# Normalised hybrid attention block with index selection, gating, output projection and residual

A Trainium2 kernel in raw Bass, and a series of changes to it. Each change is traced through the code, then its result is given.

The kernel streams weight blocks through a four-slot ring: SyncE loads `w_raw`, ScalarE writes the rounded part `w_hi`, VectorE writes the remainder `w_lo`, and TensorE runs three matmuls per tile into one half of `acc`, chosen by `g % 2`. The semaphores `w_landed`, `hi_done`, `lo_done` and `mm_done` order one ring slot, and `acc_out` frees an accumulator half. Between weight units, attention scores, softmax and value products run through the four `aux` banks, with GpSimd preparing queries. The gated result is transposed, split again and multiplied by the output weights. VectorE adds the residual, ScalarE squares `z` into `zsq`, and a final root-mean-square scale is applied to `z_gain` before the stores.

## The inputs

The reference program's inputs, by name, type and shape:

~~~text
x: float32 [1, 256, 2048]
norm_gain: float32 [1, 2048]
w_in: float32 [1, 2048, 9296]
rel_bias: float32 [1, 8, 257]
w_out: float32 [1, 2048, 2048]
final_gain: float32 [2048]
~~~

## The kernel

This version passes the check below. Parts that the changes do not touch are left out, as marked.

~~~python
import concourse.bass as bass
from concourse import mybir
from contextlib import ExitStack
P = 128
D = 2048
T = 256
TM = T // P
KT = D // P
CB = 512
HD = 128
HEADS = 8
CHUNK = 64
MAX_REL = 128
IDX_H, IDX_D = 16, 64
TOP = 64
EPS = 1e-6
NARROW = IDX_D + IDX_H
QK_SCALE = HD ** -0.5
IDX_SCALE = IDX_H ** -0.5 * IDX_D ** -0.5
BIG = 1e30
MASKED = -1e30
NOT_ADMITTED = -1e38
TAKEN = -3e38
G_QI, G_QB, G_KB, G_V, G_QKA, G_GATE, G_OUT, G_END = 0, 2, 4, 6, 10, 14, 18, 22
UK = 2
UNITS = KT // UK
RING = 4
AHEAD = RING
def hybrid_block(nc, xT, x, norm_gain, w_blocks, w_narrow, rel_bias, wo_blocks, final_gain, out):
    f32 = mybir.dt.float32
    f32r = mybir.dt.float32r
    ALU = mybir.AluOpType
    ACT = mybir.ActivationFunctionType
    AX = mybir.AxisListType
    ds = bass.ds
    with ExitStack() as ctx:
        def sb(name, shape, dt=f32):
            return ctx.enter_context(nc.sbuf_tensor(name, shape, dt))
        def pb(name, shape):
            return ctx.enter_context(nc.psum_tensor(name, shape, f32))
        def sem(name):
            return ctx.enter_context(nc.semaphore(name))
        w_raw = sb("w_raw", [P, RING, UK * CB])
        w_hi = sb("w_hi", [P, RING, UK, CB], f32r)
        w_lo = sb("w_lo", [P, RING, UK, CB], f32r)
        nw_raw = sb("nw_raw", [P, KT * NARROW])
        nw_hi = sb("nw_hi", [P, KT, NARROW], f32r)
        nw_lo = sb("nw_lo", [P, KT, NARROW], f32r)
        a_hi = sb("a_hi", [P, KT, T], f32r)
        a_lo = sb("a_lo", [P, KT, T], f32r)
        v = sb("v", [P, 4, TM, CB])
        x_nat = v[:, :, :, :].rearrange("p b m c -> p (b m c)").rearrange("p (m d) -> p m d", m=TM)
        o = sb("o", [P, 4, TM, CB])
        z_gain = o[:, :, :, :].rearrange("p b m c -> p (b m c)").rearrange("p (m d) -> p m d", m=TM)
        qk = sb("qk", [P, 8, 2 * T])
        qiT = sb("qiT", [P, 4, 2 * T])
# ... lines 57 to 71 left out
        dist0 = sb("dist0", [P, P])
        bias = sb("bias", [P, HEADS, T])
        bias_ext = sb("bias_ext", [HEADS, 3 * P])
        bias_row = sb("bias_row", [HEADS, 2 * MAX_REL + 1])
        neg_slope = sb("neg_slope", [P, HEADS])
        qscale = sb("qscale", [P, 1])
        ones = sb("ones", [P, 1])
        p1 = sb("p1", [P, 2, T])
        p0 = sb("p0", [P, 2, P])
        pT1 = sb("pT1", [P, 2, 2, P])
        pT0 = sb("pT0", [P, 2, P])
        neg_max = sb("neg_max", [P, 2, 2])
        p_sum = sb("p_sum", [P, 2, 2])
        p_inv = sb("p_inv", [P, 2, 2])
        t_gate = sb("t_gate", [P, TM, CB])
        z = sb("z", [P, TM, CB])
        ident = sb("ident", [P, P])
        gain = sb("gain", [P, KT])
        fgain = sb("fgain", [P, D])
        ssq = sb("ssq", [P, TM])
        rstd = sb("rstd", [P, TM])
        half_rstd = sb("half_rstd", [P, TM])
        zsq = sb("zsq", [P, TM, 4])
        zpart = sb("zpart", [P, TM])
        zrstd = sb("zrstd", [P, TM])
        xT_land = qk[:, :, :].rearrange("p c t -> p (c t)").rearrange("p (k t) -> p k t", k=KT)
        acc = pb("acc", [P, 4 * CB])
        aux = [pb(f"aux{i}", [P, CB]) for i in range(4)]
        w_landed = [sem(f"w_landed{s}") for s in range(RING)]
        hi_done = sem("hi_done")
        lo_done = sem("lo_done")
        mm_done = sem("mm_done")
        first_landed = sem("first_landed")
        xT_landed = [sem(f"xT_landed{c}") for c in range(UNITS)]
        nw_landed = sem("nw_landed")
        gain_landed = sem("gain_landed")
        row_landed = sem("row_landed")
        fgain_landed = sem("fgain_landed")
        ext_ready = sem("ext_ready")
        ext_stored = sem("ext_stored")
        bias_landed = sem("bias_landed")
        res_landed = sem("res_landed")
        out_landed = sem("out_landed")
        cleared = sem("cleared")
        patterned = sem("patterned")
# ... lines 117 to 124 left out
        ssq_done = sem("ssq_done")
        var_done = sem("var_done")
        std_done = sem("std_done")
        rstd_done = sem("rstd_done")
# ... lines 129 to 141 left out
        pen_step = sem("pen_step")
        bias_masked = sem("bias_masked")
        scored = sem("scored")
        biased = sem("biased")
        max_done = sem("max_done")
        exp_done = sem("exp_done")
        inv_done = sem("inv_done")
        pt_done = sem("pt_done")
        pv_done = sem("pv_done")
        o_out = sem("o_out")
        tanh_done = sem("tanh_done")
        y_done = sem("y_done")
        ytr_done = sem("ytr_done")
        yhi_done = sem("yhi_done")
        ylo_done = sem("ylo_done")
        zsq_done = sem("zsq_done")
        zg_done = sem("zg_done")
        tail_done = sem("tail_done")
        part_sum = sem("part_sum")
        part_var = sem("part_var")
        fin_std = sem("fin_std")
        fin_rstd = sem("fin_rstd")
        scalar_scaled = sem("scalar_scaled")
        vector_scaled = sem("vector_scaled")
        bias_dram = nc.dram_tensor("bias_dram", (P, HEADS, T), f32, kind="Internal").ap()
        AUX01_INDEX, AUX01_PAIRS, AUX01_Y = 2, 10, 18
        AUX23_BLOCKS, AUX23_B, AUX23_A, AUX23_Y = 0, 6, 14, 18
        HALF = CHUNK
        def flat(t):
            return t.rearrange("p a b -> p (a b)")
        v_flat = v[:, :, :, :].rearrange("p b m c -> p (b m c)")
        o_flat = o[:, :, :, :].rearrange("p b m c -> p (b m c)")
        qnow_flat = flat(q_now[:, :, :])
        nhi_flat, nlo_flat = flat(nw_hi[:, :, :]), flat(nw_lo[:, :, :])
        ki_hi, ki_lo = nhi_flat[:, 0:2 * T], nlo_flat[:, 0:2 * T]
        qi_hi, qi_lo = nhi_flat[:, 2 * T:4 * T], nlo_flat[:, 2 * T:4 * T]
        sq_sum, sq_x = o_flat[:, 0:UK * T], o_flat[:, UK * T:2 * UK * T]
        PAIR = 2 * HD
        VECTOR_PARTS = ((0, slice(0, D // 2)), (0, slice(D // 2, D)), (1, slice(0, CB)), (1, slice(2 * CB, D)))
        SCALAR_PART = slice(CB, 2 * CB)
        def place(pair, m):
            return (pair // 2) * (TM * CB) + (pair % 2) * PAIR + m * CB
        block = ctx.enter_context(nc.Block())
        @block.sync
        def _(sp):
            def load(u, src):
                sp.dma_start(w_raw[:, u % RING, :], src).then_inc(w_landed[u % RING], 16)
            sp.dma_start(gain[:, :], norm_gain).then_inc(gain_landed, 16)
            sp.dma_start(xT_land[:, 0, :], xT[:, 0, :]).then_inc(first_landed, 16)
            sp.dma_start(w_raw[:, 0, 0:CB], w_blocks[0, 0, :, 0:CB]).then_inc(first_landed, 16)
            sp.dma_start(xT_land[:, 1, :], xT[:, 1, :]).then_inc(xT_landed[0], 16)
            sp.dma_start(w_raw[:, 0, CB:2 * CB], w_blocks[0, 0, :, CB:2 * CB]).then_inc(w_landed[0], 16)
            for u in range(1, UNITS):
                k = slice(UK * u, UK * u + UK)
                sp.dma_start(xT_land[:, k, :], xT[:, k, :]).then_inc(xT_landed[u], 16)
                if u >= RING:
                    sp.wait_ge(lo_done, u - RING + 1)
                load(u, w_blocks[0, u, :, :])
            sp.dma_start(nw_raw[:, :], w_narrow).then_inc(nw_landed, 16)
            with sp.Fori(1, G_OUT) as g:
                for u in range(UNITS):
                    sp.wait_ge(lo_done, g * UNITS + (u - RING + 1))
                    load(u, w_blocks[ds(g, 1), u, :, :].rearrange("o p c -> (o p) c"))
            with sp.Fori(G_OUT, G_END) as g:
                for u in range(UNITS):
                    sp.wait_ge(lo_done, g * UNITS + (u - RING + 1))
                    load(u, wo_blocks[ds(g - G_OUT, 1), u, :, :].rearrange("o p c -> (o p) c"))
            for n, (m, c) in enumerate(VECTOR_PARTS):
                sp.wait_ge(vector_scaled, n + 1)
                sp.dma_start(out[m * P:m * P + P, c], z_gain[:, m, c]).then_inc(out_landed, 16)
            sp.wait_ge(out_landed, 16 * (len(VECTOR_PARTS) + 1))
        @block.gpsimd
        def _(pool):
            pool.dma_start(bias_row[:, :], rel_bias).then_inc(row_landed, 16)
            nc.gpsimd.memset(ki_bd[:, :, :], 0.0).then_inc(cleared, 1)
            nc.gpsimd.memset(ident[:, :], 0.0).then_inc(cleared, 1)
            nc.gpsimd.memset(ones[:, :], 1.0).then_inc(cleared, 1)
            nc.gpsimd.memset(qscale[:, :], QK_SCALE).then_inc(cleared, 1)
            for h in range(HEADS):
                nc.gpsimd.memset(neg_slope[:, h:h + 1], -(2.0 ** (-8.0 * (h + 1) / HEADS))).then_inc(cleared, 1)
            pool.wait_ge(cleared, 4 + HEADS)
            nc.gpsimd.affine_select(out=ident[:, :], in_=ident[:, :], compare_op=ALU.not_equal, fill=1.0,
                                    base=0, pattern=[[-1, P]], channel_multiplier=1).then_inc(patterned, 1)
            nc.gpsimd.iota(dist[:, :], pattern=[[-1, T]], base=P, channel_multiplier=1,
                           allow_small_or_imprecise_dtypes=True).then_inc(patterned, 1)
            pool.wait_ge(first_landed, 32)
            for u in range(UNITS):
                pool.wait_ge(xT_landed[u], 16)
                x_u = flat(xT_land[:, UK * u:UK * u + UK, :])
                if u == 0:
                    nc.gpsimd.tensor_tensor(sq_sum, x_u, x_u, ALU.mult).then_inc(sq_step, 1)
                    continue
                pool.wait_ge(sq_step, 2 * u - 1)
                nc.gpsimd.tensor_tensor(sq_x, x_u, x_u, ALU.mult).then_inc(sq_step, 1)
                pool.wait_ge(sq_step, 2 * u)
                nc.gpsimd.tensor_tensor(sq_sum, sq_sum, sq_x, ALU.add).then_inc(sq_step, 1)
            def split_q(i):
                pool.wait_ge(aux_read[2], AUX23_BLOCKS + 1 + i // 2)
                pool.wait_ge(aux_read[3], AUX23_BLOCKS + 1 + i // 2)
                chunk = qiT[:, i, :]
                nc.gpsimd.tensor_tensor(qi_hi, chunk, ones[:, :].broadcast_to((P, 2 * T)),
                                        ALU.mult).then_inc(qhi_done, 1)
                pool.wait_ge(qhi_done, i + 1)
                nc.gpsimd.tensor_tensor(qi_lo, chunk, qi_hi.bitcast(f32), ALU.subtract).then_inc(qnow_ready, 1)
# ... lines 246 to 254 left out
            pool.wait_ge(ext_stored, 16)
            pool.dma_start(bias[:, :, :], bias_dram).then_inc(bias_landed, 16)
            pool.dma_start(fgain[:, :], final_gain.partition_broadcast(P)).then_inc(fgain_landed, 16)
            def scaled(chunk):
                nc.gpsimd.tensor_tensor(qnow_flat, flat(qk[:, ds(chunk, 1), :]),
                                        qscale[:, :].broadcast_to((P, 2 * T)), ALU.mult).then_inc(qnow_ready, 1)
            pool.wait_ge(iscored, 2 * 4)
            pool.wait_ge(aux_read[2], AUX23_B)
# ... lines 263 to 275 left out
        def _(pe):
            def mm3(dst, k, m, hi, lo, start, stop):
                t = slice(m * P, m * P + P)
                nc.tensor.matmul(dst, a_hi[:, k, t], hi, start=start, stop=False)
                nc.tensor.matmul(dst, a_hi[:, k, t], lo, start=False, stop=False)
                return nc.tensor.matmul(dst, a_lo[:, k, t], hi, start=False, stop=stop)
            def unit(g, u):
                if u == 0 and not (isinstance(g, int) and g < 2):
                    pe.wait_ge(acc_out[0], g - 1)
                    pe.wait_ge(acc_out[1], g - 1)
                pe.wait_ge(lo_done, g * UNITS + (u + 1))
                for kk in range(UK):
                    k = u * UK + kk
                    for m in range(TM):
                        dst = acc[:, ds((g % 2) * (TM * CB) + m * CB, CB)]
                        last = mm3(dst, k, m, w_hi[:, u % RING, kk, :], w_lo[:, u % RING, kk, :],
                                   k == 0, k == KT - 1)
                last.then_inc(mm_done, 1)
            def transposes(tb, g, used):
                pe.wait_ge(acc_out[0], g + 1)
                pe.wait_ge(acc_out[1], g + 1)
                for half in range(2):
                    if used is not None:
                        pe.wait_ge(aux_read[2 + half], used)
                    for h in range(2):
                        for m in range(TM):
                            c = (2 * half + h) * HD
                            last = nc.tensor.transpose(aux[2 + half][:, h * T + m * P:h * T + m * P + P],
                                                       stage[:, m, c:c + HD], ident[:, :])
                    last.then_inc(tr_done, 1)
# ... lines 306 to 338 left out
            pe.wait_ge(aux_read[0], 1)
            pe.wait_ge(var_done, 1)
            for m in range(TM):
                last = nc.tensor.transpose(aux[1][:, m * P:m * P + NARROW], narrow[:, m * P:m * P + P],
# ... lines 343 to 354 left out
                def index_pair(c):
                    pe.wait_ge(klo_done, 1)
                    pe.wait_ge(qnow_ready, i + 1)
                    pe.wait_ge(aux_read[0], 2 * i + (AUX01_INDEX + c))
                    pe.wait_ge(aux_read[1], 2 * i + (AUX01_INDEX + c))
                    for n, (q, k) in enumerate(((qi_hi, ki_hi), (qi_hi, ki_lo), (qi_lo, ki_hi))):
                        nc.tensor.matmul(aux[0][:, :], q[:, c * T + P:c * T + T], k, start=(n == 0), stop=(n == 2))
                    for n, (q, k) in enumerate(((qi_hi, ki_hi), (qi_hi, ki_lo), (qi_lo, ki_hi))):
                        last = nc.tensor.matmul(aux[1][:, 0:2 * P], q[:, c * T:c * T + P],
                                                k.rearrange("p (h t) -> p h t", h=2)[:, :, 0:P],
                                                start=(n == 0), stop=(n == 2))
                    last.then_inc(iscored, 1)
# ... lines 367 to 381 left out
            def score_pair(pair, k_chunk):
                pe.wait_ge(qnow_ready, pair + 5)
                pe.wait_ge(aux_read[0], pair + AUX01_PAIRS)
                pe.wait_ge(aux_read[1], pair + AUX01_PAIRS)
                for h in range(2):
                    nc.tensor.matmul(aux[0][:, h * T:h * T + T], q_now[:, h, P:T],
                                     flat(qk[:, ds(k_chunk, 1), h * T:h * T + T]), start=True, stop=True)
                for h in range(2):
                    last = nc.tensor.matmul(aux[1][:, h * P:h * P + P], q_now[:, h, 0:P],
                                            flat(qk[:, ds(k_chunk, 1), h * T:h * T + P]), start=True, stop=True)
                last.then_inc(scored, 1)
            def transpose_pair(pair, used2):
                pe.wait_ge(exp_done, pair + 1)
                pe.wait_ge(aux_read[2], used2)
                for h in range(2):
                    for kt in range(TM):
                        c = (2 * h + kt) * P
                        nc.tensor.transpose(aux[2][:, c:c + P], p1[:, h, kt * P:kt * P + P], ident[:, :])
                for h in range(2):
                    last = nc.tensor.transpose(aux[1][:, h * P:h * P + P], p0[:, h, :], ident[:, :])
                last.then_inc(pt_done, 1)
            def value_pair(pair, used2, used3):
# ... lines 404 to 406 left out
                for h in range(2):
                    for kt in range(TM):
                        nc.tensor.matmul(aux[3][:, h * HD:h * HD + HD], pT1[:, h, kt, :],
                                         v_flat[:, ds(place(pair, kt) + h * HD, HD)],
                                         start=(kt == 0), stop=(kt == TM - 1))
                for h in range(2):
                    last = nc.tensor.matmul(aux[3][:, (2 + h) * HD:(3 + h) * HD], pT0[:, h, :],
                                            v_flat[:, ds(place(pair, 0) + h * HD, HD)], start=True, stop=True)
                last.then_inc(pv_done, 1)
            with pe.Fori(0, 4) as i:
# ... lines 417 to 427 left out
                unit(g + 1, 1)
                transposes(None, g, used + 1)
            def gate_block(g, i):
                used = i + AUX23_A
                unit(g, 2)
                pe.wait_ge(aux_read[2], (i // 2) * 2 + (AUX23_B + 6))
                pe.wait_ge(aux_read[3], (i // 2) * 2 + (AUX23_B + 6))
                score_pair(i + 4, i + 4)
                for u in (3, 4, 5):
                    unit(g, u)
                transpose_pair(i + 4, used)
                unit(g, 6)
                value_pair(i + 4, used, used)
                unit(g, 7)
# ... lines 442 to 446 left out
            def y_transposes(q):
                pe.wait_ge(y_done, 2 * (q // 2) + 2)
                if q < 4:
                    pe.wait_ge(aux_read[q], AUX01_Y if q < 2 else AUX23_Y)
                else:
                    pe.wait_ge(ylo_done, q - 3)
                for kk in range(UK):
                    for m in range(TM):
                        c = (q % 2) * PAIR + kk * HD
                        last = nc.tensor.transpose(aux[q % 4][:, kk * T + m * P:kk * T + m * P + P],
                                                   o[:, q // 2, m, c:c + HD], ident[:, :])
                last.then_inc(ytr_done, 1)
            for q in range(4):
                y_transposes(q)
            for u in range(UNITS):
                pe.wait_ge(ylo_done, u + 1)
                unit(G_OUT, u)
                if u < 4:
                    y_transposes(u + 4)
            with pe.Fori(G_OUT + 1, G_END - 1) as g:
                for u in range(UNITS):
                    unit(g, u)
            g = G_END - 1
            for u in range(UNITS - RING):
                unit(g, u)
            for m in range(TM):
                for u in range(UNITS - RING, UNITS):
                    pe.wait_ge(lo_done, g * UNITS + (u + 1))
                    for kk in range(UK):
                        k = u * UK + kk
                        bank = ((g % 2) * TM + m) * CB
                        last = mm3(acc[:, bank:bank + CB], k, m, w_hi[:, u % RING, kk, :], w_lo[:, u % RING, kk, :],
                                   False, k == KT - 1)
                last.then_inc(tail_done, 1)
        @block.scalar
        def _(act):
            def split_hi(g, c):
                u = c % UNITS
                s = u % RING
                act.wait_ge(w_landed[s], g * (16 * UNITS // RING) + 16 * (c // RING + 1))
                if not (isinstance(g, int) and g * UNITS + c < RING):
                    act.wait_ge(mm_done, g * UNITS + (c - RING + 1))
                nc.scalar.activation(flat(w_hi[:, s, :, :]), w_raw[:, s, :], ACT.Copy).then_inc(hi_done, 1)
            def block_out(g, dst, tr=None):
                act.wait_ge(mm_done, g * UNITS + UNITS)
                if tr is not None:
                    act.wait_ge(tr_done, tr)
                nc.scalar.activation(dst, acc[:, ds((g % 2) * (TM * CB), CB)], ACT.Copy,
                                     scale=rstd[:, 0:1]).then_inc(acc_out[0], 1)
            def first_half_out(tb, dst):
                act.wait_ge(tr_done, 2 * tb + 1)
                nc.scalar.activation(dst, aux[2][:, :], ACT.Copy).then_inc(aux_read[2], 1)
            nc.scalar.preload_act_table(ACT.Exp)
            act.wait_ge(gain_landed, 16)
            def a_part(k):
                nc.scalar.activation(a_hi[:, k, :], xT_land[:, k, :], ACT.Copy,
                                     scale=gain[:, k:k + 1]).then_inc(ahi_done, 1)
            act.wait_ge(first_landed, 32)
            a_part(0)
            nc.scalar.activation(w_hi[:, 0, 0, :], w_raw[:, 0, 0:CB], ACT.Copy).then_inc(first_hi, 1)
            act.wait_ge(xT_landed[0], 16)
            a_part(1)
            act.wait_ge(w_landed[0], 16)
            nc.scalar.activation(w_hi[:, 0, 1, :], w_raw[:, 0, CB:2 * CB], ACT.Copy).then_inc(hi_done, 1)
            for u in range(1, UNITS):
                act.wait_ge(xT_landed[u], 16)
                for k in range(UK * u, UK * u + UK):
                    a_part(k)
                split_hi(0, u)
            nc.scalar.preload_act_table(ACT.Sqrt)
            for c in (8, 9, 10):
                split_hi(0, c)
            act.wait_ge(nw_landed, 16)
            nc.scalar.activation(flat(nw_hi[:, :, :]), nw_raw[:, :], ACT.Copy).then_inc(nhi_done, 1)
            act.wait_ge(var_done, 1)
            nc.scalar.activation(rstd[:, :], ssq[:, :], ACT.Sqrt).then_inc(std_done, 1)
            for c in (11, 12):
                split_hi(0, c)
# ... lines 525 to 533 left out
            act.wait_ge(narrow_done, 1)
            nc.scalar.activation(narrow[:, :], aux[0][0:NARROW, 0:T], ACT.Copy).then_inc(aux_read[0], 1)
            split_hi(0, 18)
            act.wait_ge(aux_read[0], 2)
            nc.scalar.activation(ki_hi, flat(ki_bd[:, :, :]), ACT.Copy).then_inc(khi_done, 1)
            split_hi(0, 19)
            block_out(1, stage[:, 0, :], 2)
# ... lines 541 to 545 left out
                def index_relu(c):
                    act.wait_ge(iscored, 2 * i + (c + 1))
                    act.wait_ge(isum_done, 2 * i + (c + 1))
                    nc.scalar.activation(flat(relu1[:, :, :]), aux[0][:, :], ACT.Relu).then_inc(aux_read[0], 1)
                    nc.scalar.activation(flat(relu0[:, :, :]), aux[1][:, 0:2 * P],
                                         ACT.Relu).then_inc(aux_read[1], 1)
# ... lines 552 to 569 left out
            def exps(pair):
                for t, p in enumerate((p1, p0)):
                    act.wait_ge(max_done, 2 * pair + (t + 1))
                    for h in range(2):
                        last = nc.scalar.activation(p[:, h, :], p[:, h, :], ACT.Exp, bias=neg_max[:, t, h:h + 1],
                                                    accum_out=p_sum[:, t, h:h + 1])
                last.then_inc(exp_done, 1)
            def pT0_out(pair):
                act.wait_ge(pt_done, pair + 1)
                nc.scalar.activation(flat(pT0[:, :, :]), aux[1][:, 0:2 * P], ACT.Copy).then_inc(aux_read[1], 1)
            with act.Fori(0, 4) as i:
                g = i + G_QKA
# ... lines 582 to 593 left out
            def gate_block(g, i):
                split_hi(g, 6)
                split_hi(g, 7)
                exps(i + 4)
                split_hi(g, 8)
                split_hi(g, 9)
                pT0_out(i + 4)
                split_hi(g, 10)
            def tanh_gate(g, m):
                act.wait_ge(mm_done, g * UNITS + UNITS)
                nc.scalar.activation(t_gate[:, m, :], acc[:, ds((g % 2) * (TM * CB) + m * CB, CB)], ACT.Tanh,
                                     scale=half_rstd[:, m:m + 1]).then_inc(tanh_done, 1)
            with act.Fori(0, 3) as i:
                g = i + G_GATE
# ... lines 608 to 614 left out
            def y_hi(q):
                act.wait_ge(ytr_done, q + 1)
                nc.scalar.activation(flat(a_hi[:, UK * q:UK * q + UK, :]), aux[q % 4][:, :],
                                     ACT.Copy).then_inc(yhi_done, 1)
            act.wait_ge(mm_done, G_OUT * UNITS)
            y_hi(0)
# ... lines 621 to 626 left out
            for q in range(4, 8):
                y_hi(q)
                split_hi(G_OUT, q)
            nc.scalar.preload_act_table(ACT.Sqrt)
            def square(b, m):
                act.wait_ge(acc_out[m], b + (G_OUT + 1))
                nc.scalar.activation(t_gate[:, m, :], z[:, m, :], ACT.Square,
                                     accum_out=zsq[:, m, ds(b, 1)]).then_inc(zsq_done, 1)
            for c in range(8, 12):
                split_hi(G_OUT, c)
            square(0, 0)
            square(0, 1)
            with act.Fori(1, 3) as b:
                for c in range(4, 12):
                    split_hi(b + G_OUT, c)
                square(b, 0)
                square(b, 1)
            for c in range(4, 8):
                split_hi(G_END - 1, c)
            act.wait_ge(part_var, 1)
            for m in range(TM):
                square(3, m)
                act.wait_ge(zsq_done, 7 + m)
                nc.scalar.activation(zrstd[:, m:m + 1], zsq[:, m, 3:4], ACT.Sqrt, bias=zpart[:, m:m + 1],
                                     scale=1.0 / D).then_inc(fin_std, 1)
            act.wait_ge(fin_rstd, 2)
            act.wait_ge(zg_done, 8)
            nc.scalar.activation(z_gain[:, 1, SCALAR_PART], z_gain[:, 1, SCALAR_PART], ACT.Copy,
                                 scale=zrstd[:, 1:2]).then_inc(scalar_scaled, 1)
            act.wait_ge(scalar_scaled, 1)
            act.dma_start(out[P:2 * P, SCALAR_PART], z_gain[:, 1, SCALAR_PART]).then_inc(out_landed, 16)
        @block.vector
        def _(dve):
            def split_lo(g, c):
                s = c % RING
                dve.wait_ge(hi_done, g * UNITS + (c + 1))
                nc.vector.tensor_tensor(flat(w_lo[:, s, :, :]), w_raw[:, s, :], flat(w_hi[:, s, :, :]).bitcast(f32),
                                        ALU.subtract).then_inc(lo_done, 1)
            def block_out(g, dst, tr=None):
                dve.wait_ge(mm_done, g * UNITS + UNITS)
                if tr is not None:
                    dve.wait_ge(tr_done, tr)
                nc.vector.tensor_scalar(dst, acc[:, ds((g % 2) * (TM * CB) + CB, CB)], rstd[:, 1:2], None,
                                        ALU.mult).then_inc(acc_out[1], 1)
            def second_half_out(tb, dst):
                dve.wait_ge(tr_done, 2 * tb + 2)
                nc.vector.tensor_copy(dst, aux[3][:, :]).then_inc(aux_read[3], 1)
            dve.wait_ge(row_landed, 16)
            nc.vector.tensor_copy(bias_ext[:, 0:P - 1],
# ... lines 676 to 678 left out
            def a_part(k):
                dve.wait_ge(ahi_done, k + 1)
                nc.vector.scalar_tensor_tensor(a_lo[:, k, :], xT_land[:, k, :], gain[:, k:k + 1],
                                               a_hi[:, k, :].bitcast(f32), ALU.mult,
                                               ALU.subtract).then_inc(alo_done, 1)
            for k in range(UK):
                a_part(k)
                dve.wait_ge((first_hi, hi_done)[k], 1)
                nc.vector.tensor_tensor(w_lo[:, 0, k, :], w_raw[:, 0, k * CB:k * CB + CB],
                                        w_hi[:, 0, k, :].bitcast(f32),
                                        ALU.subtract).then_inc((first_lo, lo_done)[k], 1)
            for u in range(1, UNITS):
# ... lines 691 to 695 left out
            dve.wait_ge(patterned, 2)
            nc.vector.scalar_tensor_tensor(dist[:, :], dist[:, :], -1.0, dist[:, :], ALU.mult,
                                           ALU.max).then_inc(pen_step, 1)
            for c in (8, 9, 10):
                split_lo(0, c)
            dve.wait_ge(ssq_done, 1)
            nc.vector.tensor_scalar(ssq[:, :], aux[1][:, 0:TM], 1.0 / D, EPS, ALU.mult, ALU.add).then_inc(var_done, 1)
            dve.wait_ge(std_done, 1)
            nc.vector.reciprocal(rstd[:, :], rstd[:, :]).then_inc(rstd_done, 1)
            dve.wait_ge(rstd_done, 1)
            nc.vector.tensor_scalar(half_rstd[:, :], rstd[:, :], 0.5, None, ALU.mult).then_inc(rstd_done, 1)
            dve.wait_ge(nhi_done, 1)
            nc.vector.tensor_tensor(flat(nw_lo[:, :, :]), nw_raw[:, :], flat(nw_hi[:, :, :]).bitcast(f32),
# ... lines 709 to 718 left out
            for m in range(TM):
                for h in range(2):
                    nc.vector.tensor_scalar(ki_nat[:, m, h * IDX_D:(h + 1) * IDX_D],
                                            aux[1][:, m * P:m * P + IDX_D], rstd[:, m:m + 1], None, ALU.mult)
                nc.vector.tensor_scalar(w_idx[:, m, :], aux[1][:, m * P + IDX_D:m * P + NARROW], rstd[:, m:m + 1],
                                        IDX_SCALE, ALU.mult, ALU.mult).then_inc(aux_read[1], 1)
            split_lo(0, 18)
            dve.wait_ge(kit_done, 1)
# ... lines 727 to 769 left out
                def top_round(r):
                    pairs = ((iscore1, top1), (iscore0, top0))
                    dve.wait_ge(top_step, 8 * i + (4 * r + 2))
                    nc.vector.memset(carrier[:, :], 0.0)
                    for score, top in pairs:
                        nc.vector.max(top[:, :], score[:, :]).then_inc(top_step, 1)
                    dve.wait_ge(top_step, 8 * i + (4 * r + 4))
                    nc.vector.memset(carrier[:, :], 0.0)
                    for score, top in pairs:
                        nc.vector.match_replace(score[:, :], top[:, :], score[:, :], TAKEN).then_inc(top_step, 1)
# ... lines 780 to 790 left out
            dve.wait_ge(top_step, 34)
            nc.vector.tensor_scalar(dist1[:, :], iscore1[:, :], TAKEN, BIG, ALU.not_equal, ALU.mult).then_inc(pen_step, 1)
            nc.vector.tensor_scalar(dist0[:, :], iscore0[:, :], TAKEN, BIG, ALU.not_equal, ALU.mult).then_inc(pen_step, 1)
            dve.wait_ge(pen_step, 3)
            nc.vector.tensor_tensor(dist1[:, :], dist1[:, :], dist[:, :], ALU.add).then_inc(pen_step, 1)
            nc.vector.tensor_tensor(dist0[:, :], dist0[:, :], dist[:, P:T], ALU.add).then_inc(pen_step, 1)
            dve.wait_ge(bias_landed, 16)
            nc.vector.memset(bias[0:HALF, :, T - CHUNK:T], MASKED).then_inc(bias_masked, 1)
            dve.wait_ge(bias_masked, 1)
            dve.wait_ge(pen_step, 5)
            dve.wait_ge(cleared, 4 + HEADS)
            def maxima(pair):
                for t, p in enumerate((p1, p0)):
                    if t == 0:
                        dve.wait_ge(aux_read[0], pair + (AUX01_PAIRS + 1))
                    else:
                        dve.wait_ge(biased, pair + 1)
                    nc.vector.tensor_reduce(neg_max[:, t, :], p[:, :, :], AX.X, ALU.max,
                                            negate=True).then_inc(max_done, 1)
            def bias_b(pair):
                dve.wait_ge(scored, pair + 1)
                for t, (p, d, bank, n) in enumerate(((p1, dist1, aux[0], T), (p0, dist0, aux[1], P))):
                    for h in range(2):
                        last = nc.vector.scalar_tensor_tensor(p[:, h, :], d[:, :], neg_slope[:, ds(2 * pair + h, 1)],
                                                              bank[:, h * n:h * n + n], ALU.mult, ALU.add)
                    last.then_inc(aux_read[0] if t == 0 else biased, 1)
            def bias_a(i):
                pair = i + 4
                dve.wait_ge(scored, pair + 1)
                nc.vector.tensor_tensor(p1[:, :, :], aux[0][:, :].rearrange("p (h k) -> p h k", h=2),
                                        bias[:, ds(2 * i, 2), :], ALU.add).then_inc(aux_read[0], 1)
                nc.vector.tensor_tensor(p0[:, :, :], aux[1][:, 0:2 * P].rearrange("p (h k) -> p h k", h=2),
                                        bias[:, ds(2 * i, 2), P:T], ALU.add).then_inc(biased, 1)
            def pT1_out(pair):
                dve.wait_ge(exp_done, pair + 1)
                nc.vector.reciprocal(flat(p_inv[:, :, :]), flat(p_sum[:, :, :])).then_inc(inv_done, 1)
                dve.wait_ge(pt_done, pair + 1)
                nc.vector.tensor_copy(pT1[:, :, :, :].rearrange("p h k q -> p (h k q)"),
                                      aux[2][:, :]).then_inc(aux_read[2], 1)
            def outputs(pair):
                dve.wait_ge(pv_done, pair + 1)
                dve.wait_ge(inv_done, pair + 1)
                for t in range(2):
                    last = nc.vector.tensor_tensor(
                        o_flat[:, ds(place(pair, 1 - t), PAIR)].rearrange("p (h d) -> p h d", h=2),
                        aux[3][:, t * PAIR:t * PAIR + PAIR].rearrange("p (h d) -> p h d", h=2),
                        p_inv[:, t, :].unsqueeze(2).broadcast_to((P, 2, HD)), ALU.mult)
                last.then_inc(aux_read[3], 1)
# ... lines 839 to 854 left out
            def gate_block(g, i):
                split_lo(g, 6)
                bias_a(i)
                maxima(i + 4)
                split_lo(g, 7)
                split_lo(g, 8)
                pT1_out(i + 4)
                split_lo(g, 9)
                split_lo(g, 10)
                outputs(i + 4)
            def gated(g, i, m):
                ob = o_flat[:, ds(i * (TM * CB) + m * CB, CB)]
                dve.wait_ge(tanh_done, 2 * i + (m + 1))
                dve.wait_ge(aux_read[3], i + (AUX23_A + 1))
                nc.vector.scalar_tensor_tensor(ob, acc[:, ds((g % 2) * (TM * CB) + m * CB, CB)],
                                               half_rstd[:, m:m + 1], ob, ALU.mult, ALU.mult).then_inc(acc_out[m], 1)
                dve.wait_ge(acc_out[m], g + 1)
                nc.vector.scalar_tensor_tensor(ob, t_gate[:, m, :], 1.0, ob, ALU.add, ALU.mult).then_inc(y_done, 1)
            with dve.Fori(0, 3) as i:
                g = i + G_GATE
# ... lines 875 to 880 left out
            def y_lo(q):
                dve.wait_ge(yhi_done, q + 1)
                nc.vector.tensor_tensor(flat(a_lo[:, UK * q:UK * q + UK, :]), aux[q % 4][:, :],
                                        flat(a_hi[:, UK * q:UK * q + UK, :]).bitcast(f32),
                                        ALU.subtract).then_inc(ylo_done, 1)
# ... lines 886 to 893 left out
            for q in range(4, 8):
                y_lo(q)
                split_lo(G_OUT, q)
            def residual(g, b, tiles=(0, 1)):
                for m in tiles:
                    nc.vector.tensor_tensor(z[:, m, :], acc[:, ds((g % 2) * (TM * CB) + m * CB, CB)],
                                            v_flat[:, ds(m * D + b * CB, CB)], ALU.add).then_inc(acc_out[m], 1)
                for m in tiles:
                    dve.wait_ge(acc_out[m], g + 1)
                    nc.vector.tensor_tensor(o_flat[:, ds(m * D + b * CB, CB)], z[:, m, :], fgain[:, ds(b * CB, CB)],
                                            ALU.mult).then_inc(zg_done, 1)
            for c in range(8, 12):
                split_lo(G_OUT, c)
            dve.wait_ge(res_landed, 16)
            dve.wait_ge(fgain_landed, 16)
            dve.wait_ge(mm_done, G_OUT * UNITS + UNITS)
            residual(G_OUT, 0)
            with dve.Fori(1, 3) as b:
                for c in range(4, 12):
                    split_lo(b + G_OUT, c)
                dve.wait_ge(zsq_done, 2 * b)
                dve.wait_ge(mm_done, b * UNITS + (G_OUT * UNITS + UNITS))
                residual(b + G_OUT, b)
            for c in range(4, 8):
                split_lo(G_END - 1, c)
            dve.wait_ge(zsq_done, 6)
            nc.vector.tensor_reduce(zpart[:, :], zsq[:, :, 0:3], AX.X, ALU.add).then_inc(part_sum, 1)
            dve.wait_ge(part_sum, 1)
            nc.vector.tensor_scalar(zpart[:, :], zpart[:, :], 1.0 / D, EPS, ALU.mult, ALU.add).then_inc(part_var, 1)
            for m in range(TM):
                dve.wait_ge(tail_done, m + 1)
                residual(G_END - 1, 3, (m,))
                dve.wait_ge(fin_std, m + 1)
                nc.vector.reciprocal(zrstd[:, m:m + 1], zrstd[:, m:m + 1]).then_inc(fin_rstd, 1)
                dve.wait_ge(fin_rstd, m + 1)
                dve.wait_ge(zg_done, 7 + m)
                for part in (part for tile, part in VECTOR_PARTS if tile == m):
                    nc.vector.tensor_scalar(z_gain[:, m, part], z_gain[:, m, part], zrstd[:, m:m + 1], None,
                                            ALU.mult).then_inc(vector_scaled, 1)
_OFFSETS = {"qa": 0, "ka": 1024, "va": 2048, "ga": 3072, "qb": 4096, "kb": 5120, "vb": 6144, "gb": 7168, "qi": 8192}
_STREAM = ["qi", "qb", "kb", "vb", "va", "qa", "ka", "gb", "ga"]
def kernel(x, norm_gain, w_in, rel_bias, w_out, final_gain):
    import numpy as np
    import concourse.bacc as bacc
    from concourse.bass_utils import run_bass_kernel_spmd
    x, w_in, w_out = np.asarray(x)[0], np.asarray(w_in)[0], np.asarray(w_out)[0]
    def units(w):
        return w.reshape(UNITS, UK, P, CB).transpose(0, 2, 1, 3).reshape(UNITS, P, UK * CB)
    starts = [_OFFSETS[name] + half * CB for name in _STREAM for half in range(2)]
    narrow = w_in[:, 9216:9216 + NARROW]
    w_out = np.concatenate([w_out[D // 2:], w_out[:D // 2]])
    arrays = {
        "xT": x.T.reshape(KT, P, T).transpose(1, 0, 2),
        "x": x.reshape(TM, P, D).transpose(1, 0, 2),
        "norm_gain": np.asarray(norm_gain)[0].reshape(KT, P).T,
        "w_blocks": np.stack([units(w_in[:, c:c + CB]) for c in starts]),
        "w_narrow": narrow.reshape(KT, P, NARROW).transpose(1, 0, 2).reshape(P, KT * NARROW),
        "rel_bias": np.asarray(rel_bias)[0],
        "wo_blocks": np.stack([units(w_out[:, c:c + CB]) for c in range(0, D, CB)]),
        "final_gain": np.asarray(final_gain),
    }
    arrays = {name: np.ascontiguousarray(a) for name, a in arrays.items()}
    nc = bacc.Bacc("TRN2", target_bir_lowering=False, num_devices=1)
    args = [nc.dram_tensor(name, a.shape, mybir.dt.from_np(a.dtype), kind="ExternalInput").ap()
            for name, a in arrays.items()]
    out = nc.dram_tensor("out", (T, D), mybir.dt.float32, kind="ExternalOutput").ap()
    hybrid_block(nc, *args, out)
    r = run_bass_kernel_spmd(nc, [arrays], core_ids=[0])
    return r.results[0]["out"].reshape(1, T, D)
~~~

## The check

Each version is built for the chip and then run in the instruction-level simulator with its race detector on. The run must end, and the outputs must be finite and agree with the reference within bounds. A version can fail by a data race (a PSUM bank conflict among them), a semaphore race, a deadlock, NaN or inf, wrong values, a read of memory that it has not written, or a refusal by the build. The simulator fills memory that was never written with NaN and refuses most reads of bytes that still belong to an earlier tile.

## Change 1, to the kernel above

~~~diff
--- before.py
+++ after.py
@@ -92,7 +92,6 @@
         rstd = sb("rstd", [P, TM])
         half_rstd = sb("half_rstd", [P, TM])
         zsq = sb("zsq", [P, TM, 4])
-        zpart = sb("zpart", [P, TM])
         zrstd = sb("zrstd", [P, TM])
         xT_land = qk[:, :, :].rearrange("p c t -> p (c t)").rearrange("p (k t) -> p k t", k=KT)
         acc = pb("acc", [P, 4 * CB])
@@ -157,12 +156,10 @@
         zsq_done = sem("zsq_done")
         zg_done = sem("zg_done")
         tail_done = sem("tail_done")
-        part_sum = sem("part_sum")
-        part_var = sem("part_var")
+        fin_sum = sem("fin_sum")
         fin_std = sem("fin_std")
         fin_rstd = sem("fin_rstd")
-        scalar_scaled = sem("scalar_scaled")
-        vector_scaled = sem("vector_scaled")
+        fin_ready = [sem("fin_ready0"), sem("fin_ready1")]
         bias_dram = nc.dram_tensor("bias_dram", (P, HEADS, T), f32, kind="Internal").ap()
         AUX01_INDEX, AUX01_PAIRS, AUX01_Y = 2, 10, 18
         AUX23_BLOCKS, AUX23_B, AUX23_A, AUX23_Y = 0, 6, 14, 18
@@ -177,8 +174,7 @@
         qi_hi, qi_lo = nhi_flat[:, 2 * T:4 * T], nlo_flat[:, 2 * T:4 * T]
         sq_sum, sq_x = o_flat[:, 0:UK * T], o_flat[:, UK * T:2 * UK * T]
         PAIR = 2 * HD
-        VECTOR_PARTS = ((0, slice(0, D // 2)), (0, slice(D // 2, D)), (1, slice(0, CB)), (1, slice(2 * CB, D)))
-        SCALAR_PART = slice(CB, 2 * CB)
+        VECTOR_QUARTERS = ((0, 0), (0, 1), (1, 0))
         def place(pair, m):
             return (pair // 2) * (TM * CB) + (pair % 2) * PAIR + m * CB
         block = ctx.enter_context(nc.Block())
@@ -206,10 +202,11 @@
                 for u in range(UNITS):
                     sp.wait_ge(lo_done, g * UNITS + (u - RING + 1))
                     load(u, wo_blocks[ds(g - G_OUT, 1), u, :, :].rearrange("o p c -> (o p) c"))
-            for n, (m, c) in enumerate(VECTOR_PARTS):
-                sp.wait_ge(vector_scaled, n + 1)
+            for n, (m, h) in enumerate(VECTOR_QUARTERS):
+                c = slice(h * (D // 2), (h + 1) * (D // 2))
+                sp.wait_ge(fin_ready[1], n + 1)
                 sp.dma_start(out[m * P:m * P + P, c], z_gain[:, m, c]).then_inc(out_landed, 16)
-            sp.wait_ge(out_landed, 16 * (len(VECTOR_PARTS) + 1))
+            sp.wait_ge(out_landed, 64)
         @block.gpsimd
         def _(pool):
             pool.dma_start(bias_row[:, :], rel_bias).then_inc(row_landed, 16)
@@ -643,18 +640,15 @@
                 square(b, 1)
             for c in range(4, 8):
                 split_hi(G_END - 1, c)
-            act.wait_ge(part_var, 1)
             for m in range(TM):
                 square(3, m)
-                act.wait_ge(zsq_done, 7 + m)
-                nc.scalar.activation(zrstd[:, m:m + 1], zsq[:, m, 3:4], ACT.Sqrt, bias=zpart[:, m:m + 1],
-                                     scale=1.0 / D).then_inc(fin_std, 1)
+                act.wait_ge(var_done, 2 + m)
+                nc.scalar.activation(zrstd[:, m:m + 1], zrstd[:, m:m + 1], ACT.Sqrt).then_inc(fin_std, 1)
             act.wait_ge(fin_rstd, 2)
-            act.wait_ge(zg_done, 8)
-            nc.scalar.activation(z_gain[:, 1, SCALAR_PART], z_gain[:, 1, SCALAR_PART], ACT.Copy,
-                                 scale=zrstd[:, 1:2]).then_inc(scalar_scaled, 1)
-            act.wait_ge(scalar_scaled, 1)
-            act.dma_start(out[P:2 * P, SCALAR_PART], z_gain[:, 1, SCALAR_PART]).then_inc(out_landed, 16)
+            nc.scalar.activation(z_gain[:, 1, D // 2:D], z_gain[:, 1, D // 2:D], ACT.Copy,
+                                 scale=zrstd[:, 1:2]).then_inc(fin_ready[0], 1)
+            act.wait_ge(fin_ready[0], 1)
+            act.dma_start(out[P:2 * P, D // 2:D], z_gain[:, 1, D // 2:D]).then_inc(out_landed, 16)
         @block.vector
         def _(dve):
             def split_lo(g, c):
@@ -917,19 +911,22 @@
             for c in range(4, 8):
                 split_lo(G_END - 1, c)
             dve.wait_ge(zsq_done, 6)
-            nc.vector.tensor_reduce(zpart[:, :], zsq[:, :, 0:3], AX.X, ALU.add).then_inc(part_sum, 1)
-            dve.wait_ge(part_sum, 1)
-            nc.vector.tensor_scalar(zpart[:, :], zpart[:, :], 1.0 / D, EPS, ALU.mult, ALU.add).then_inc(part_var, 1)
             for m in range(TM):
                 dve.wait_ge(tail_done, m + 1)
                 residual(G_END - 1, 3, (m,))
+                dve.wait_ge(zsq_done, 7 + m)
+                nc.vector.tensor_reduce(zrstd[:, m:m + 1], zsq[:, m, :], AX.X, ALU.add).then_inc(fin_sum, 1)
+                dve.wait_ge(fin_sum, m + 1)
+                nc.vector.tensor_scalar(zrstd[:, m:m + 1], zrstd[:, m:m + 1], 1.0 / D, EPS, ALU.mult,
+                                        ALU.add).then_inc(var_done, 1)
                 dve.wait_ge(fin_std, m + 1)
                 nc.vector.reciprocal(zrstd[:, m:m + 1], zrstd[:, m:m + 1]).then_inc(fin_rstd, 1)
                 dve.wait_ge(fin_rstd, m + 1)
                 dve.wait_ge(zg_done, 7 + m)
-                for part in (part for tile, part in VECTOR_PARTS if tile == m):
-                    nc.vector.tensor_scalar(z_gain[:, m, part], z_gain[:, m, part], zrstd[:, m:m + 1], None,
-                                            ALU.mult).then_inc(vector_scaled, 1)
+                for h in (h for tile, h in VECTOR_QUARTERS if tile == m):
+                    c = slice(h * (D // 2), (h + 1) * (D // 2))
+                    nc.vector.tensor_scalar(z_gain[:, m, c], z_gain[:, m, c], zrstd[:, m:m + 1], None,
+                                            ALU.mult).then_inc(fin_ready[1], 1)
 _OFFSETS = {"qa": 0, "ka": 1024, "va": 2048, "ga": 3072, "qb": 4096, "kb": 5120, "vb": 6144, "gb": 7168, "qi": 8192}
 _STREAM = ["qi", "qb", "kb", "vb", "va", "qa", "ka", "gb", "ga"]
 def kernel(x, norm_gain, w_in, rel_bias, w_out, final_gain):
~~~

The change sums all four `zsq` columns on VectorE once each tile's last square is done, takes `Sqrt` of `zrstd` in place, and has ScalarE scale and store the second half of tile 1. Two things are to be checked: whether `fin_rstd` at 2 orders every write to `z_gain[:, 1, D // 2:D]` before ScalarE reads it, and whether `var_done` keeps correct counts for all its waiters.

`z_gain[:, 1, D // 2:D]` holds blocks 2 and 3 of tile 1, both written by the multiply in `residual`. Block 2's multiply is among the first six `zg_done` increments, and VectorE waits for 7 in the m = 0 trip. After block 3's multiply come `tensor_reduce`, a wait for `fin_sum` at 2, `tensor_scalar`, a wait for `fin_std` at 2, and the `reciprocal` that takes `fin_rstd` to 2. The wait for `fin_rstd` at 2 counts this `reciprocal`, a later compute instruction on VectorE, so it covers both multiplies, and ScalarE reads finished data. VectorE's own scaling covers `((0, 0), (0, 1), (1, 0))`, which excludes this slice.

`var_done` gets 1 from the `ssq` statistic, then 2 and 3 from the tail's `tensor_scalar`. The waits at 1 on TensorE and ScalarE are met by the first and stay met. `act.wait_ge(var_done, 2 + m)` is met by tile m's own variance, and `square(3, m)`, which VectorE awaits through `zsq_done`, is issued before that wait.

Verdict: it passes the check.

Result: the version passed the check.

## Change 2, to the kernel above

This one passes the check and is taken as given; a later change starts from it.

~~~diff
--- before.py
+++ after.py
@@ -91,7 +91,7 @@
         ssq = sb("ssq", [P, TM])
         rstd = sb("rstd", [P, TM])
         half_rstd = sb("half_rstd", [P, TM])
-        zsq = sb("zsq", [P, TM, 4])
+        zsq = sb("zsq", [P, TM, 5])
         zpart = sb("zpart", [P, TM])
         zrstd = sb("zrstd", [P, TM])
         xT_land = qk[:, :, :].rearrange("p c t -> p (c t)").rearrange("p (k t) -> p k t", k=KT)
~~~

## Change 3, on top of change 1

~~~diff
--- before.py
+++ after.py
@@ -91,7 +91,8 @@
         ssq = sb("ssq", [P, TM])
         rstd = sb("rstd", [P, TM])
         half_rstd = sb("half_rstd", [P, TM])
-        zsq = sb("zsq", [P, TM, 4])
+        zsq = sb("zsq", [P, TM, 5])
+        zpart = sb("zpart", [P, TM])
         zrstd = sb("zrstd", [P, TM])
         xT_land = qk[:, :, :].rearrange("p c t -> p (c t)").rearrange("p (k t) -> p k t", k=KT)
         acc = pb("acc", [P, 4 * CB])
~~~

The change gives `zsq` a fifth column per tile and declares a buffer `zpart`, while the instructions stay the same. Two things are to be checked: whether every column that `tensor_reduce` takes in through `zsq[:, m, :]` has been written before it is read, and whether the added `zpart` fits in SBUF without any instruction depending on its contents.

`square(b, m)` writes one column, `zsq[:, m, ds(b, 1)]`. Its calls give b = 0, then 1 and 2 from `act.Fori(1, 3)`, then 3, for each m. These eight calls are the eight increments that `dve.wait_ge(zsq_done, 7 + m)` counts up to, and they fill columns 0 to 3. With shape `[P, TM, 5]`, the slice in `nc.vector.tensor_reduce(zrstd[:, m:m + 1], zsq[:, m, :], AX.X, ALU.add)` now spans columns 0 to 4. In the m = 0 trip VectorE passes the wait at 7 with four of the five columns written, and the reduction also takes in column 4, which lies outside the range of b. The simulator fills unwritten memory with NaN, and the check fails a version for that read; a chip would add whatever the bytes held into the sum of squares.

`zpart` adds 8 bytes per partition, and `zsq` another 8. The final statistic passes through `zrstd` alone: the sum, the `Sqrt` and the `reciprocal` all write it. The spare buffer feeds none of them, so it is harmless, and the fault is the widened full-row read.

Verdict: it reads memory that it has not written, or goes out of bounds.

Result: the version read memory that it had not written, or went out of bounds.

~~~text
RuntimeError: Attempt to read data for sbuf tensor zsq (id: 55) accessed memory that's partially uninitialized
~~~

## Change 4, on top of change 2

~~~diff
--- before.py
+++ after.py
@@ -157,6 +157,7 @@
         zsq_done = sem("zsq_done")
         zg_done = sem("zg_done")
         tail_done = sem("tail_done")
+        z_done = sem("z_done")
         part_sum = sem("part_sum")
         part_var = sem("part_var")
         fin_std = sem("fin_std")
@@ -177,6 +178,7 @@
         qi_hi, qi_lo = nhi_flat[:, 2 * T:4 * T], nlo_flat[:, 2 * T:4 * T]
         sq_sum, sq_x = o_flat[:, 0:UK * T], o_flat[:, UK * T:2 * UK * T]
         PAIR = 2 * HD
+        TAIL = ((0, 0, CB), (1, 0, CB // 2), (1, CB // 2, CB // 2))
         VECTOR_PARTS = ((0, slice(0, D // 2)), (0, slice(D // 2, D)), (1, slice(0, CB)), (1, slice(2 * CB, D)))
         SCALAR_PART = slice(CB, 2 * CB)
         def place(pair, m):
@@ -469,14 +471,14 @@
             g = G_END - 1
             for u in range(UNITS - RING):
                 unit(g, u)
-            for m in range(TM):
+            for m, c, n in TAIL:
                 for u in range(UNITS - RING, UNITS):
                     pe.wait_ge(lo_done, g * UNITS + (u + 1))
                     for kk in range(UK):
                         k = u * UK + kk
-                        bank = ((g % 2) * TM + m) * CB
-                        last = mm3(acc[:, bank:bank + CB], k, m, w_hi[:, u % RING, kk, :], w_lo[:, u % RING, kk, :],
-                                   False, k == KT - 1)
+                        first = ((g % 2) * TM + m) * CB + c
+                        last = mm3(acc[:, first:first + n], k, m, w_hi[:, u % RING, kk, c:c + n],
+                                   w_lo[:, u % RING, kk, c:c + n], False, k == KT - 1 and c + n == CB)
                 last.then_inc(tail_done, 1)
         @block.scalar
         def _(act):
@@ -643,14 +645,17 @@
                 square(b, 1)
             for c in range(4, 8):
                 split_hi(G_END - 1, c)
-            act.wait_ge(part_var, 1)
-            for m in range(TM):
-                square(3, m)
-                act.wait_ge(zsq_done, 7 + m)
-                nc.scalar.activation(zrstd[:, m:m + 1], zsq[:, m, 3:4], ACT.Sqrt, bias=zpart[:, m:m + 1],
-                                     scale=1.0 / D).then_inc(fin_std, 1)
+            for n, (m, c, cols) in enumerate(TAIL):
+                act.wait_ge(z_done, n + 1)
+                nc.scalar.activation(t_gate[:, m, c:c + cols], z[:, m, c:c + cols], ACT.Square,
+                                     accum_out=zsq[:, m, 3 + c // cols:4 + c // cols]).then_inc(zsq_done, 1)
+                if c + cols == CB:
+                    act.wait_ge(zsq_done, 7 + n)
+                    act.wait_ge(part_var, m + 1)
+                    nc.scalar.activation(zrstd[:, m:m + 1], zsq[:, m, 3 + c // cols:4 + c // cols], ACT.Sqrt,
+                                         bias=zpart[:, m:m + 1], scale=1.0 / D).then_inc(fin_std, 1)
             act.wait_ge(fin_rstd, 2)
-            act.wait_ge(zg_done, 8)
+            act.wait_ge(zg_done, 6)
             nc.scalar.activation(z_gain[:, 1, SCALAR_PART], z_gain[:, 1, SCALAR_PART], ACT.Copy,
                                  scale=zrstd[:, 1:2]).then_inc(scalar_scaled, 1)
             act.wait_ge(scalar_scaled, 1)
@@ -916,17 +921,29 @@
                 residual(b + G_OUT, b)
             for c in range(4, 8):
                 split_lo(G_END - 1, c)
-            dve.wait_ge(zsq_done, 6)
-            nc.vector.tensor_reduce(zpart[:, :], zsq[:, :, 0:3], AX.X, ALU.add).then_inc(part_sum, 1)
-            dve.wait_ge(part_sum, 1)
-            nc.vector.tensor_scalar(zpart[:, :], zpart[:, :], 1.0 / D, EPS, ALU.mult, ALU.add).then_inc(part_var, 1)
-            for m in range(TM):
-                dve.wait_ge(tail_done, m + 1)
-                residual(G_END - 1, 3, (m,))
+            def partial_variance(m, pieces, squares):
+                dve.wait_ge(zsq_done, squares)
+                nc.vector.tensor_reduce(zpart[:, m:m + 1], zsq[:, m, 0:pieces], AX.X, ALU.add).then_inc(part_sum, 1)
+                dve.wait_ge(part_sum, m + 1)
+                nc.vector.tensor_scalar(zpart[:, m:m + 1], zpart[:, m:m + 1], 1.0 / D, EPS, ALU.mult,
+                                        ALU.add).then_inc(part_var, 1)
+            partial_variance(0, 3, 6)
+            for n, (m, c, cols) in enumerate(TAIL):
+                first = ((G_END - 1) % 2 * TM + m) * CB + c
+                column = 3 * CB + c
+                dve.wait_ge(tail_done, n + 1)
+                nc.vector.tensor_tensor(z[:, m, c:c + cols], acc[:, first:first + cols],
+                                        v_flat[:, m * D + column:m * D + column + cols], ALU.add).then_inc(z_done, 1)
+                dve.wait_ge(z_done, n + 1)
+                nc.vector.tensor_tensor(z_gain[:, m, column:column + cols], z[:, m, c:c + cols],
+                                        fgain[:, column:column + cols], ALU.mult).then_inc(zg_done, 1)
+                if c + cols < CB:
+                    partial_variance(m, 4, 7 + n)
+                    continue
                 dve.wait_ge(fin_std, m + 1)
                 nc.vector.reciprocal(zrstd[:, m:m + 1], zrstd[:, m:m + 1]).then_inc(fin_rstd, 1)
                 dve.wait_ge(fin_rstd, m + 1)
-                dve.wait_ge(zg_done, 7 + m)
+                dve.wait_ge(zg_done, 7 + n)
                 for part in (part for tile, part in VECTOR_PARTS if tile == m):
                     nc.vector.tensor_scalar(z_gain[:, m, part], z_gain[:, m, part], zrstd[:, m:m + 1], None,
                                             ALU.mult).then_inc(vector_scaled, 1)
~~~

The change splits tile 1's final output block into two column halves, each with its own matmuls, residual and square, and folds the first half's square into `zpart`. Two things are to be checked: whether VectorE may read the first half of the `acc` bank while TensorE's second-half matmuls can follow, and whether `zsq_done`, `part_var` and `zg_done` reach each awaited count only after the data it guards.

`TAIL` gives tile 1 the entries `(1, 0, CB // 2)` and `(1, CB // 2, CB // 2)`. With g = 21, `first` is 1536 for one and 1792 for the other, so their columns are 1536 to 1791 and 1792 to 2047 of `acc`. A bank holds 512 fp32 values, which puts both in bank 3 over all 128 partitions. The second entry's last matmul raises `tail_done` to 2. TensorE then issues 24 more matmuls into bank 3; their `lo_done` waits repeat counts already passed, so nothing holds them. Meanwhile VectorE passes `dve.wait_ge(tail_done, n + 1)` with n = 1 and reads `acc[:, first:first + cols]` from that bank. The Trainium skill's page "PSUM — Partial Sum Buffer" counts a TensorE write beside a VectorE read of one bank and quadrant as a collision even at disjoint columns. The two are unordered, so they conflict, on a chip as well.

The counts hold. `zsq_done` reaches 7, 8 and 9 with the three squares, `part_var` reaches 2 after tile 1's partial sum, and `zg_done` at 6 covers `SCALAR_PART`. The shared bank breaks this version.

Verdict: it fails with a data race.

Result: the version failed with a data race.

~~~text
PsumBankConflict: PSUM bank conflict (core 0): DVE READ(acc) and the earlier PE WRITE(acc) both use PSUM bank 3, partitions 0-31, and nothing orders them: the earlier instruction is PE instruction #2469 and engine DVE is only synchronized with PE instructions through #2458. Two engines may not access one 2048-byte PSUM bank within the same 32-partition quadrant at the same time, reads included and whether or not their bytes overlap (here partitions 0-127 on PE and 0-127 on DVE): the bank is one single-ported RAM per partition and the hardware does not arbitrate. On trn2 the NEFF runs to completion and NRT reports TRAINIUM_NC_ERROR_TYPE_PSUM_COLLISION (NRT_EXEC_COMPLETED_WITH_ERR, code 1004), a colliding read can return corrupted data and a colliding Activation or DVE write is mostly dropped; measured for every pairing of a PE write, an Activation read or write and a DVE read or write in one block, clean across quadrants and across banks. Order the two with a semaphore wait, or put them on different banks. (neuron-cc's scheduler fences such pairs, in a pass concourse does not run; Tile serializes the accesses to each PSUM bank.)
[cut]
~~~
